# Reordering of head outputs in the attention loop, of the gate and merge steps and their weight requests in the recurrent branch, with engine and PSUM pool changes there

A Trainium2 kernel in Tile, reviewed for correctness before it was run.

## The reference

~~~python
import math
import jax, jax.numpy as jnp
from jax import lax
import numpy as np
D_MODEL = 1024
BATCH = 1
SEQ = 512
DEPTH = 1
CTX_LEN = 256
GRID_W = 64
W_BRANCH = D_MODEL
N_BRANCH = 3
LRU_BLOCKS = 8
LRU_BW = W_BRANCH // LRU_BLOCKS
LRU_C = 8.0
CONV_W = 4
DIFF_HEAD_DIM = 64
DIFF_V_DIM = 2 * DIFF_HEAD_DIM
DIFF_HEADS = W_BRANCH // DIFF_V_DIM
SGU_GROUPS = 8
CHUNK = 128
Q_BLOCK = 128
ROPE_BASE = 10000.0
LN_EPS = 1e-5
RMS_EPS = 1e-5
D_IN = 9 * W_BRANCH + N_BRANCH * D_MODEL
SPLIT_POINTS = tuple(W_BRANCH * i for i in range(1, 10))
f32 = jnp.float32
kernel_name = "hybrid_rglru_diffattn_sgu_diffusion_block"
def layer_norm(x, g, b):
    xf = x.astype(f32)
    mu = jnp.mean(xf, axis=-1, keepdims=True)
    var = jnp.mean(jnp.square(xf - mu), axis=-1, keepdims=True)
    return ((xf - mu) * lax.rsqrt(var + LN_EPS) * g.astype(f32) + b.astype(f32)).astype(x.dtype)
def modulate(h, shift, scale):
    return h * (1 + scale) + shift
def split_proj(h, w_in, b_in):
    z = jnp.einsum('btd,de->bte', h, w_in) + b_in
    return jnp.split(z, SPLIT_POINTS, axis=-1)
def centred_dwconv(x, w, b):
    T = x.shape[1]
    left = CONV_W // 2
    xp = jnp.pad(x, ((0, 0), (left, CONV_W - 1 - left), (0, 0)))
    y = b + xp[:, 0:T] * w[0]
    for k in range(1, CONV_W):
        y = y + xp[:, k:k + T] * w[k]
    return y
def block_diag(x, w):
    B, T, _ = x.shape
    xg = x.reshape(B, T, LRU_BLOCKS, LRU_BW)
    return jnp.einsum('btgi,gij->btgj', xg, w).reshape(B, T, W_BRANCH)
def _lin_comb(e1, e2):
    a1, b1 = e1
    a2, b2 = e2
    return a1 * a2, a2 * b1 + b2
def rglru_scan(xc, w_a, b_a, w_x, b_x, lam, h0, reverse):
    r = jax.nn.sigmoid(block_diag(xc, w_a) + b_a).astype(f32)
    i = jax.nn.sigmoid(block_diag(xc, w_x) + b_x).astype(f32)
    log_a = -LRU_C * r * jax.nn.softplus(-lam.astype(f32))
    a = jnp.exp(log_a)
    bt = jnp.sqrt(-jnp.expm1(2.0 * log_a)) * (i * xc.astype(f32))
    if reverse:
        a, bt = a[:, ::-1], bt[:, ::-1]
    bt = bt.at[:, 0].add(a[:, 0] * h0)
    _, h = lax.associative_scan(_lin_comb, (a, bt), axis=1)
    h_last = h[:, -1]
    if reverse:
        h = h[:, ::-1]
    return h.astype(xc.dtype), h_last
def axial_rope_tables(n_tokens):
    rows = n_tokens // GRID_W
    row = jnp.repeat(jnp.arange(rows), GRID_W).astype(f32)
    col = jnp.tile(jnp.arange(GRID_W), rows).astype(f32)
    nf = DIFF_HEAD_DIM // 4
    freqs = ROPE_BASE ** (-jnp.arange(nf, dtype=f32) / nf)
    ang = jnp.concatenate([row[:, None] * freqs, col[:, None] * freqs], axis=-1)
    return jnp.cos(ang), jnp.sin(ang)
def apply_axial_rope(x, cos, sin):
    T = x.shape[1]
    nf = DIFF_HEAD_DIM // 4
    xr = x.reshape(x.shape[:-1] + (2, 2, nf))
    x1, x2 = xr[..., 0, :], xr[..., 1, :]
    c = cos.reshape(T, 1, 1, 2, nf).astype(x.dtype)
    s = sin.reshape(T, 1, 1, 2, nf).astype(x.dtype)
    out = jnp.stack([x1 * c - x2 * s, x1 * s + x2 * c], axis=-2)
    return out.reshape(x.shape)
def diff_attn_core(q, k, v, lam):
    s = jnp.einsum('bqhmd,bkhmd->bhmqk', q.astype(f32), k.astype(f32)) * (DIFF_HEAD_DIM ** -0.5)
    p = jax.nn.softmax(s, axis=-1)
    w = p[:, :, 0] - lam * p[:, :, 1]
    return jnp.einsum('bhqk,bkhe->bqhe', w, v.astype(f32)).astype(v.dtype)
def latent_diff_attention(q, k_all, v_all, lam):
    B, T = q.shape[:2]
    nblk = T // Q_BLOCK
    qb = q.reshape((B, nblk, Q_BLOCK) + q.shape[2:]).swapaxes(0, 1)
    out = lax.map(lambda qi: diff_attn_core(qi, k_all, v_all, lam), qb)
    return out.swapaxes(0, 1).reshape(B, T, DIFF_HEADS, DIFF_V_DIM)
def diff_head_out(o, g, lam_init):
    of = o.astype(f32)
    of = of * lax.rsqrt(jnp.mean(jnp.square(of), axis=-1, keepdims=True) + RMS_EPS)
    of = of * g.astype(f32) * (1.0 - lam_init)
    B, T = o.shape[:2]
    return of.reshape(B, T, W_BRANCH).astype(o.dtype)
def spatial_gating(u, v, ln_g, ln_b, w_s, b_s):
    B, T, W = v.shape
    vn = layer_norm(v, ln_g, ln_b)
    vc = vn.reshape(B, T // CHUNK, CHUNK, SGU_GROUPS, W // SGU_GROUPS)
    s = jnp.einsum('gpq,bnqgc->bnpgc', w_s, vc) + b_s.T[:, :, None]
    return u * s.reshape(B, T, W)
def merge_branches(h_a, g_a, attn, g_b, sgu, g_c, gates, w_branch, w_out):
    y_a = (h_a * jax.nn.silu(g_a)) @ w_branch[0]
    y_b = (attn * jax.nn.silu(g_b)) @ w_branch[1]
    y_c = (sgu * jax.nn.silu(g_c)) @ w_branch[2]
    s_a, s_b, s_c = jnp.split(jax.nn.sigmoid(gates), N_BRANCH, axis=-1)
    return (s_a * y_a + s_b * y_b + s_c * y_c) @ w_out
def setup_inputs(seed: int = 0) -> dict:
    key = jax.random.key(seed)
    ks = jax.random.split(key, 26)
    L = DEPTH
    beta = (8.0 * DEPTH) ** -0.25
    def nrm(k, shape, s):
        return jax.random.normal(k, shape, f32) * s
    u = jax.random.uniform(ks[14], (L, 2, W_BRANCH), f32, 0.9, 0.999)
    a = u ** (1.0 / LRU_C)
    return {
        "x": nrm(ks[0], (BATCH, SEQ, D_MODEL), 1.0),
        "c": nrm(ks[1], (BATCH, D_MODEL), 1.0),
        "ctx": nrm(ks[2], (BATCH, CTX_LEN, D_MODEL), 1.0),
        "c_ctx": nrm(ks[3], (D_MODEL,), 1.0),
        "w_ada": nrm(ks[4], (L, D_MODEL, 3 * D_MODEL), 0.5 * D_MODEL ** -0.5),
        "b_ada": nrm(ks[5], (L, 3 * D_MODEL), 0.01),
        "w_in": nrm(ks[6], (L, D_MODEL, D_IN), D_MODEL ** -0.5),
        "b_in": nrm(ks[7], (L, D_IN), 0.01),
        "conv_w": nrm(ks[8], (L, CONV_W, W_BRANCH), CONV_W ** -0.5),
        "conv_b": nrm(ks[9], (L, W_BRANCH), 0.01),
        "lru_wa": nrm(ks[10], (L, 2, LRU_BLOCKS, LRU_BW, LRU_BW), LRU_BW ** -0.5),
        "lru_ba": nrm(ks[11], (L, 2, W_BRANCH), 0.01),
        "lru_wx": nrm(ks[12], (L, 2, LRU_BLOCKS, LRU_BW, LRU_BW), LRU_BW ** -0.5),
        "lru_bx": nrm(ks[13], (L, 2, W_BRANCH), 0.01),
        "lru_lambda": jnp.log(a) - jnp.log1p(-a),
        "diff_lambda": nrm(ks[15], (L, 4, DIFF_HEAD_DIM), 0.1),
        "diff_norm_g": 1.0 + nrm(ks[16], (L, DIFF_V_DIM), 0.02),
        "sgu_ln_g": 1.0 + nrm(ks[17], (L, W_BRANCH), 0.02),
        "sgu_ln_b": nrm(ks[18], (L, W_BRANCH), 0.01),
        "sgu_w": nrm(ks[19], (L, SGU_GROUPS, CHUNK, CHUNK), 0.5 * CHUNK ** -0.5),
        "sgu_b": 1.0 + nrm(ks[20], (L, SGU_GROUPS, CHUNK), 0.02),
        "w_branch": nrm(ks[21], (L, N_BRANCH, W_BRANCH, D_MODEL), beta * W_BRANCH ** -0.5),
        "w_out": nrm(ks[22], (L, D_MODEL, D_MODEL), beta * D_MODEL ** -0.5),
        "ln_g": 1.0 + nrm(ks[23], (L, D_MODEL), 0.02),
        "ln_b": nrm(ks[24], (L, D_MODEL), 0.01),
    }
def reference(x, c, ctx, c_ctx, w_ada, b_ada, w_in, b_in, conv_w, conv_b,
              lru_wa, lru_ba, lru_wx, lru_bx, lru_lambda, diff_lambda, diff_norm_g,
              sgu_ln_g, sgu_ln_b, sgu_w, sgu_b, w_branch, w_out, ln_g, ln_b):
    alpha = (2.0 * DEPTH) ** 0.25
    B, T, _ = x.shape
    C = ctx.shape[1]
    cos, sin = axial_rope_tables(T)
    zeros = jnp.zeros((B, W_BRANCH), f32)
    for l in range(DEPTH):
        lam_init = 0.8 - 0.6 * math.exp(-0.3 * l)
        lq1, lk1, lq2, lk2 = diff_lambda[l].astype(f32)
        lam = jnp.exp(jnp.sum(lq1 * lk1)) - jnp.exp(jnp.sum(lq2 * lk2)) + lam_init
        sh_x, sc_x, gt_x = jnp.split((jax.nn.silu(c) @ w_ada[l] + b_ada[l])[:, None, :], 3, axis=-1)
        sh_c, sc_c, gt_c = jnp.split(jax.nn.silu(c_ctx) @ w_ada[l] + b_ada[l], 3, axis=-1)
        pc = split_proj(modulate(ctx, sh_c, sc_c), w_in[l], b_in[l])
        ca = centred_dwconv(pc[0], conv_w[l], conv_b[l])
        hc_f, hf_last = rglru_scan(ca, lru_wa[l, 0], lru_ba[l, 0], lru_wx[l, 0], lru_bx[l, 0],
                                   lru_lambda[l, 0], zeros, False)
        hc_b, hb_last = rglru_scan(ca, lru_wa[l, 1], lru_ba[l, 1], lru_wx[l, 1], lru_bx[l, 1],
                                   lru_lambda[l, 1], zeros, True)
        kc = pc[3].reshape(B, C, DIFF_HEADS, 2, DIFF_HEAD_DIM)
        vc = pc[4].reshape(B, C, DIFF_HEADS, DIFF_V_DIM)
        px = split_proj(modulate(x, sh_x, sc_x), w_in[l], b_in[l])
        xa = centred_dwconv(px[0], conv_w[l], conv_b[l])
        hx_f, _ = rglru_scan(xa, lru_wa[l, 0], lru_ba[l, 0], lru_wx[l, 0], lru_bx[l, 0],
                             lru_lambda[l, 0], hf_last, False)
        hx_b, _ = rglru_scan(xa, lru_wa[l, 1], lru_ba[l, 1], lru_wx[l, 1], lru_bx[l, 1],
                             lru_lambda[l, 1], hb_last, True)
        qx = apply_axial_rope(px[2].reshape(B, T, DIFF_HEADS, 2, DIFF_HEAD_DIM), cos, sin)
        kx = apply_axial_rope(px[3].reshape(B, T, DIFF_HEADS, 2, DIFF_HEAD_DIM), cos, sin)
        vx = px[4].reshape(B, T, DIFF_HEADS, DIFF_V_DIM)
        k_all = jnp.concatenate([kx, kc], axis=1)
        v_all = jnp.concatenate([vx, vc], axis=1)
        attn_x = diff_head_out(latent_diff_attention(qx, k_all, v_all, lam), diff_norm_g[l], lam_init)
        sgu_x = spatial_gating(px[6], px[7], sgu_ln_g[l], sgu_ln_b[l], sgu_w[l], sgu_b[l])
        y_x = merge_branches(hx_f + hx_b, px[1], attn_x, px[5], sgu_x, px[8], px[9],
                             w_branch[l], w_out[l])
        x_new = layer_norm(alpha * x + gt_x * y_x, ln_g[l], ln_b[l])
        if l < DEPTH - 1:
            qc = pc[2].reshape(B, C, DIFF_HEADS, 2, DIFF_HEAD_DIM)
            attn_c = diff_head_out(diff_attn_core(qc, kc, vc, lam), diff_norm_g[l], lam_init)
            sgu_c = spatial_gating(pc[6], pc[7], sgu_ln_g[l], sgu_ln_b[l], sgu_w[l], sgu_b[l])
            y_c = merge_branches(hc_f + hc_b, pc[1], attn_c, pc[5], sgu_c, pc[8], pc[9],
                                 w_branch[l], w_out[l])
            ctx = layer_norm(alpha * ctx + gt_c * y_c, ln_g[l], ln_b[l])
        x = x_new
    return x
_first_inputs = setup_inputs
def setup_inputs(seed=0):
    import zlib
    import numpy as np
    out = dict(_first_inputs(seed))
    spreads = {}
    factors = {'ctx': 6.934,
     'c_ctx': 2.736,
     'b_ada': 8.0,
     'b_in': 8.0,
     'conv_b': 8.0,
     'lru_wa': 5.93,
     'lru_ba': 8.0,
     'lru_wx': 2.83,
     'lru_bx': 8.0,
     'diff_lambda': 8.0,
     'diff_norm_g': 8.0,
     'sgu_ln_g': 8.0,
     'sgu_ln_b': 8.0,
     'sgu_w': 3.256,
     'sgu_b': 8.0,
     'ln_g': 2.905,
     'ln_b': 5.696}
    for name, (base, spread) in spreads.items():
        noise = np.random.default_rng([zlib.crc32(name.encode()), seed]).standard_normal(out[name].shape)
        drawn = base * np.exp(spread * noise) if base else spread * noise
        out[name] = __import__('jax').numpy.asarray(drawn.astype(out[name].dtype))
    for name, factor in factors.items():
        out[name] = (out[name] * factor).astype(out[name].dtype)
    return out
_narrow_inputs = setup_inputs
def setup_inputs(seed=0):
    out = dict(_narrow_inputs(seed))
    wider = {'conv_b': 3.26,
     'lru_ba': 12.0,
     'lru_bx': 12.0,
     'diff_norm_g': 12.0,
     'sgu_ln_g': 8.25,
     'sgu_ln_b': 12.0,
     'sgu_b': 12.0,
     'ln_g': 3.31,
     'ln_b': 3.27}
    for name, times in wider.items():
        mean = out[name].mean()
        out[name] = (mean + times * (out[name] - mean)).astype(out[name].dtype)
    return out
_drawn_inputs = setup_inputs
def setup_inputs(seed=0):
    import zlib
    import numpy as np
    out = dict(_drawn_inputs(seed))
    spreads = {}
    factors = {'lru_ba': 5.649, 'lru_bx': 3.766}
    for name, (base, spread) in spreads.items():
        noise = np.random.default_rng([zlib.crc32(name.encode()), seed]).standard_normal(out[name].shape)
        drawn = base * np.exp(spread * noise) if base else spread * noise
        out[name] = __import__('jax').numpy.asarray(drawn.astype(out[name].dtype))
    for name, factor in factors.items():
        out[name] = (out[name] * factor).astype(out[name].dtype)
    return out
~~~

## The kernel before

This version passed the check below.

Parts that the change does not touch are left out, as marked.

~~~python
from contextlib import ExitStack
import numpy as np
import concourse.bass as bass
import concourse.tile as tile
from concourse import mybir
from concourse.masks import make_identity
from concourse._compat import with_exitstack
F32 = mybir.dt.float32
F32R = mybir.dt.float32r
AF = mybir.ActivationFunctionType
ALU = mybir.AluOpType
PSUM = bass.MemoryType.PSUM
P = 128
D = 1024
KT = 8
T = 512
TC = 256
TA = T + TC
H = 8
CW = 256
ALPHA = 2.0 ** 0.25
EPS = 1e-5
@with_exitstack
def block_kernel(ctx, tc, x, c, cctx_in, c_ctx, w_ada, b_ada, w_in, b_in, conv_w, conv_b,
# ... lines 25 to 28 left out
    V, S, G, PE = nc.vector, nc.scalar, nc.gpsimd, nc.tensor
# ... lines 30 to 32 left out
    cp = ctx.enter_context(tc.tile_pool(name="cp", bufs=1))
    gp = ctx.enter_context(tc.tile_pool(name="gp", bufs=1))
    wp = ctx.enter_context(tc.tile_pool(name="wp", bufs=2))
    acc = ctx.enter_context(tc.tile_pool(name="acc", bufs=2, space=PSUM))
    big = ctx.enter_context(tc.tile_pool(name="big", bufs=3, space=PSUM))
    def acc_t(name):
        return acc.tile([P, 512], F32, tag="acc", name=name)
    def big_t(name):
        return big.tile([P, 1024], F32, tag="big", name=name)
    def split(dst_h, dst_l, src):
        S.copy(dst_h, src)
        V.tensor_tensor(dst_l, src, f(dst_h), ALU.subtract)
    def mm3(ps, A, B, asl, bsl, first=True, last=True):
        n = len(asl)
        for i in range(n):
            ah, al = A[0][asl[i]], A[1][asl[i]]
            bh, bl = B[0][bsl[i]], B[1][bsl[i]]
            PE.matmul(ps, ah, bh, start=(first and i == 0), stop=False)
            PE.matmul(ps, ah, bl, start=False, stop=False)
            PE.matmul(ps, al, bh, start=False, stop=(last and i == n - 1))
    def proj_cm(ps, W, X, n0, n1, ks=range(KT)):
        mm3(ps, W, X, [np.s_[:, k, :] for k in ks], [np.s_[:, k, n0:n1] for k in ks],
# ... lines 55 to 62 left out
    state = {"dma": 0, "conv": 0, "use": 0, "lo": G, "keep": None, "slot": 0}
    def want(kind, src, c0, slots=None):
        i, n = len(reqs), 1 if kind == "cm" else 2
        if slots is None:
            slots = [(state["slot"] + j) % 4 for j in range(n)]
        state["slot"] = slots[-1] + 1
        reqs.append((kind, src, c0, slots, [last.get(sl) for sl in slots]))
        for sl in slots:
            last[sl] = i
        pieces.extend([(i, 0)] if kind == "cm" else [(i, 0), (i, 1)])
    def retired(i):
        return i is None or (i < state["use"] - 1 and i != state["keep"])
    def w_dma():
        if state["dma"] >= len(pieces):
# ... lines 77 to 79 left out
        if kind == "cm":
            raw = wp.tile([P, KT, P], F32, tag="raw", bufs=3, name=f"raw{i}")
            nc.sync.dma_start(raw, src[:, c0:c0 + P].rearrange("(k p) c -> p k c", p=P))
        elif kind != "tm":
            raw = wp.tile([P, 2, 512], F32, tag="raw", bufs=3, name=f"raw{i}_{part}")
# ... lines 85 to 87 left out
        else:
            raw = wp.tile([P, KT // 2, CW], F32, tag="raw", bufs=3, name=f"raw{i}_{part}")
# ... lines 90 to 93 left out
    def w_conv(ahead=True):
# ... lines 95 to 97 left out
        if kind == "cm":
            t = wp.tile([P, 2, KT, P], F32R, tag=f"w{slots[0]}", bufs=1, name=f"w{i}")
            parts[i] = (t[:, 0], t[:, 1])
            h, l = parts[i]
        else:
            if part == 0:
                dims = [P, KT, CW] if kind == "tm" else [P, 4, 512]
                parts[i] = tuple(wp.tile(dims, F32R, tag=f"w{sl}", bufs=1, name=f"w{i}{n}")
# ... lines 106 to 108 left out
        state["hi"] = S.copy(h, raws[j])
        state["lo"].tensor_tensor(l, raws[j], f(h), ALU.subtract)
        state["conv"] += 1
        if ahead:
            w_dma()
    def pump(n=1):
        for _ in range(n):
            if state["conv"] >= len(pieces):
                return
            i, part = pieces[state["conv"]]
            if part == 0 and not all(retired(x) for x in reqs[i][4]):
                return
            w_conv()
    def w_next():
        i = state["use"]
        state["use"] += 1
        while state["conv"] < len(pieces) and pieces[state["conv"]][0] <= i:
            w_conv()
        return parts[i]
    win = w_in[0]
    def want_k(h, slots=None):
        want("cm", win, 3 * D + h * P, slots)
    def want_q(h, slots=None):
        want("cm", win, 2 * D + h * P, slots)
    def want_v(p, slots=None):
        want("tm", win, 4 * D + p * CW, slots)
    def want_gb(h, slots=None):
        want("cm", win, 5 * D + h * P, slots)
    fill = {-1: ([("gb", 0, 0)], []), 0: ([("gb", 1, 0)], []), 1: ([("gb", 2, 0)], [])}
    for p in range(3):
# ... lines 139 to 151 left out
    for i in sorted(fill):
        for kind, j, n in fill[i][0] + fill[i][1]:
            if n == 0:
                plan.append((kind, j, i))
    for h in range(2):
        want_k(h)
# ... lines 158 to 160 left out
    for kind, i, _ in plan:
# ... lines 162 to 164 left out
            want_gb(i, (next(turns),))
        else:
            want_k(i, (next(turns),))
            want_q(i, (next(turns),))
    want("cm", win, 0)
    for i in range(9):
        if i < 7:
            want("cm", win, (i + 1) * P)
        if i > 1:
            want("cm", win, D + (i - 2) * P)
        if i == 0:
            want("cm", win, 10 * D)
        if i > 0:
            want("cm", w_branch[0, 1], (i - 1) * P)
        if 0 < i < 8:
            want("cm", win, 10 * D + i * P)
    want("cm", win, D + 7 * P)
    def want_th(src, c0):
        for n in range(2):
            want(f"t{n}", src, c0, (2 * n, 2 * n + 1))
    for j in range(2):
        want_th(win, 7 * D + j * 512)
    for g in range(8):
        want("cm", win, 9 * D + g * P)
        want("cm", w_branch[0, 0], g * P)
    for j in range(2):
        want_th(win, 6 * D + j * 512)
    for g in range(8):
        want("cm", win, 8 * D + g * P)
    for g in range(8):
        want("cm", win, 11 * D + g * P)
    for g in range(8):
        want("cm", w_branch[0, 2], g * P)
    want_th(w_out[0], 0)
    for j in range(2, 4):
        want("tm", w_out[0], j * CW)
    ident = cp.tile([P, P], F32, name="ident")
    make_identity(nc, ident)
    ones = cp.tile([P, P], F32, name="ones")
    V.memset(ones, 1.0 / P)
    epst = cp.tile([P, 1], F32, name="epst")
    V.memset(epst, EPS)
    tiny = cp.tile([P, 1], F32, name="tiny")
    V.memset(tiny, 2.0 ** -100)
    halfc = cp.tile([P, 1], F32, name="halfc")
    V.memset(halfc, 0.5)
    hb = cp.tile([P, 8], F32, name="hb")
    vbg = cp.tile([P, 8], F32, name="vbg")
    sc16 = cp.tile([P, 16], F32, name="sc16")
    colB = cp.tile([P, P], F32, name="colB")
    colC = cp.tile([P, P], F32, name="colC")
    gcol = cp.tile([P, 1], F32, name="gcol")
    nlam = cp.tile([P, 1], F32, name="nlam")
    lam1 = cp.tile([P, 1], F32, name="lam1")
    vbias = cp.tile([P, 8], F32, name="vbias")
    n8sp = cp.tile([P, 16], F32, name="n8sp")
    p8sp = cp.tile([P, 16], F32, name="p8sp")
    xh = gp.tile([P, 2, KT, T], F32R, tag="x", name="xhl")
    X = (xh[:, 0], xh[:, 1])
    chl = gp.tile([P, 2, KT, TC], F32R, tag="c", name="chl")
    C = (chl[:, 0], chl[:, 1])
# ... lines 226 to 228 left out
    with tc.tile_pool(name="hd", bufs=1) as hd:
        colA = hd.tile([P, P], F32, name="colA")
        mods = hd.tile([P, 4, KT], F32, name="mods")
        xtok = hd.tile([P, 4, D], F32, name="xtok")
        ctok = hd.tile([P, 2, D], F32, name="ctok")
        rowA = hd.tile([P, P], F32, name="rowA")
# ... lines 235 to 238 left out
        w32 = hd.tile([P, KT, 32], F32, name="w32")
        V.memset(w32, 0.0)
        rowB = hd.tile([P, P], F32, name="rowB")
        rowC = hd.tile([P, P], F32, name="rowC")
        V.memset(rowB, 0.0)
        V.memset(rowC, 0.0)
        dl = hd.tile([P, 4, 64], F32, name="dl")
        adaw = {}
        def load_ada(r):
            for c0 in (256 * r, 1024 + 256 * r):
                adaw[c0] = hd.tile([P, KT, 256], F32, tag="ada", bufs=6, name=f"ada{c0}")
# ... lines 250 to 272 left out
        load_ada(1)
        w_conv(False)
        load_c(1)
        load_x(2)
# ... lines 277 to 280 left out
        load_c(3)
        tb = big_t("tcolA")
        PE.transpose(tb[:, 0:P], rowA, ident)
        V.tensor_copy(colA, tb[:, 0:P])
        sg = hd.tile([P, 16], F32, name="sg16")
# ... lines 286 to 290 left out
        def ada_mm(r):
            ps = acc_t(f"ada{r}")
            for k in range(KT):
                for j in range(4):
# ... lines 295 to 298 left out
            sb = hd.tile([P, P], F32, tag="adas", bufs=2, name=f"adas{r}")
            V.tensor_copy(sb, ps[:, 0:P])
            adas[r] = sb
        def ada_cols(r):
            tp = acc_t(f"adat{r}")
            PE.transpose(tp[:, 0:P], adas[r], ident)
            tv = tp[:, 0:P].rearrange("p (t j i) -> p t j i", t=2, j=2)
            for i in range(2):
                for sc in range(2):
# ... lines 308 to 310 left out
        def to_cm(r, i):
            tok, n = ((xtok, T), (ctok, TC))[i]
            tps = [big_t(f"x{i}_0")] if r == 0 else [acc_t(f"x{i}_{r}{j}") for j in range(2 - i)]
            pss = []
            for j in range(2):
                k = 2 * r + j
                ps = tps[j][:, 0:n] if len(tps) == 2 else tps[0][:, j * n:j * n + n]
                for tt in range(n // P):
                    PE.transpose(ps[:, tt * P:(tt + 1) * P], tok[:, tt, k * P:(k + 1) * P], ident)
                pss.append(ps)
            return pss
        def modulate(r, i, pss):
            dst, n = ((xh, T), (chl, TC))[i]
            for j in range(2):
                k = 2 * r + j
                xm = hd.tile([P, n], F32, tag=f"xm{i}", bufs=2, name=f"xm{i}_{k}")
# ... lines 327 to 329 left out
                (V if i == 0 else G).tensor_tensor(dst[:, 1, k, :], xm, f(dst[:, 0, k, :]),
                                                   ALU.subtract)
        x0 = to_cm(0, 0)
        ada_mm(0)
# ... lines 334 to 347 left out
        state["use"] = 4
        bks = [big_t(f"pre{i}") for i in range(3)]
        for h in range(2):
            pre["k", h], pre["q", h] = bks[h][:, 0:512], bks[h][:, 512:1024]
# ... lines 352 to 387 left out
        state["lo"] = G
        tb = acc_t("tcolB")
        PE.transpose(tb[:, 0:P], rowC, ident)
        PE.transpose(tb[:, P:2 * P], rowB, ident)
        V.tensor_copy(colC, tb[:, 0:P])
        V.tensor_copy(colB, tb[:, P:2 * P])
        pr = hd.tile([P, 2, 64], F32, name="pr")
        V.tensor_tensor(pr, dl[:, 0:4:2, :], dl[:, 1:4:2, :], ALU.mult)
        l2 = hd.tile([P, 2], F32, name="l2")
        V.tensor_reduce(l2, pr, mybir.AxisListType.X, ALU.add)
        e2 = hd.tile([P, 2], F32, name="e2")
        S.activation(e2, l2, AF.Exp)
        V.scalar_tensor_tensor(nlam, e2[:, 1:2], -(0.8 - 0.6), e2[:, 0:1], op0=ALU.add,
                               op1=ALU.subtract)
        V.tensor_scalar(lam1, nlam, 1.0, None, op0=ALU.add)
        V.tensor_scalar(vbias, colC[:, 32:40], lam1, None, op0=ALU.mult)
# ... lines 404 to 406 left out
    sp16 = {n: cp.tile([P, 16], F32, name="sp" + n) for n in ("ab", "mx", "y", "z2")}
# ... lines 408 to 429 left out
    ob = gp.tile([P, H, T], F32, tag="h", name="ob")
    shmask = [(i + 16) % 32 for i in range(32)]
    mp = tc.alloc_tile_pool(name="mp", bufs=1, side="right", reuse_waits="tile")
    a1 = tc.alloc_tile_pool(name="a1", bufs=1, side="right", reuse_waits="tile")
    at = tc.alloc_tile_pool(name="at", bufs=1, reuse_waits="tile")
    msb = mp.tile([P, 2, T], F32, tag="msb", name="msb")
    ropc = a1.tile([P, T], F32, name="ropc")
    rops = a1.tile([P, T], F32, name="rops")
# ... lines 438 to 444 left out
    def drain(budget):
        while chores and budget > 0:
            tags, held = [], []
            for _, t, _, after in chores:
                if after > turn[1]:
                    held.append(t)
                elif t not in tags and t not in held:
                    tags.append(t)
            if not tags:
                return
            tag = tags[1] if len(tags) > 1 and turn[0] == tags[0] else tags[0]
            j = next(j for j, ch in enumerate(chores) if ch[1] == tag)
            cost, turn[0], fn, _ = chores.pop(j)
# ... lines 458 to 463 left out
    def z_evac(ps, b, name):
        if name in ("k1", "q1"):
            z = ob[:, 6 + (name == "q1"), :]
            S.activation(z, ps, AF.Identity, bias=b)
            return z
        if len(zq) >= 2:
            drain_tag(zq.pop(0))
        z = a1.tile([P, T], F32, tag="z", bufs=2, name="z" + name)
        S.activation(z, ps, AF.Identity, bias=b)
        zq.append(name)
        return z
    def rope(z, name):
        t = {}
        def c0():
            t[0] = a1.tile([P, T], F32, tag="t1", bufs=2, name="t1" + name)
# ... lines 479 to 484 left out
    def q_evac(h, ps):
# ... lines 486 to 488 left out
        def hi():
            qds[h] = at.tile([P, 2, T], F32R, tag="qd", bufs=2, name="qd" + n)
            S.mul(qds[h][:, 0, :], z, 0.125)
        def lo():
            qd = qds[h]
            V.scalar_tensor_tensor(qd[:, 1, :], z, 0.125, f(qd[:, 0, :]),
                                   op0=ALU.mult, op1=ALU.subtract)
        chore(0.1, n, hi, 4 * h - 5)
        chore(0.7, n, lo)
    def k_split(n, h, z, sl):
        def hi():
            if h not in kds:
                kds[h] = at.tile([P, 2, TA], F32R, tag="kd", bufs=2, name=f"kd{h}")
            S.copy(kds[h][:, 0, sl], z)
        def lo():
            kd = kds[h]
            V.tensor_tensor(kd[:, 1, sl], z, f(kd[:, 0, sl]), ALU.subtract)
        w = (sl.stop - sl.start) / 960
        chore(0.1, n, hi, 4 * h - 5)
# ... lines 508 to 513 left out
    def kc_evac(h, ps):
        drain_tag(f"c{h - 1}")
        zc = a1.tile([P, TC], F32, tag="zc", bufs=1, name=f"zc{h}")
        S.activation(zc, ps, AF.Identity, bias=bcol(24 + h))
        k_split(f"c{h}", h, zc, slice(T, TA))
    def v_alloc(p, hs=(0, 1)):
        for h in (2 * p + i for i in hs):
            vhl[h] = (at.tile([P, 6, P], F32R, tag="vh", bufs=3, name=f"vh{h}"),
                      at.tile([P, 6, P], F32R, tag="vl", bufs=3, name=f"vl{h}"))
    def v_evac(p, tt, ps, hs=(0, 1)):
        for hh in hs:
            vh, vl = vhl[2 * p + hh]
            split(vh[:, tt, :], vl[:, tt, :], ps[:, hh * P:(hh + 1) * P])
    later = []
    def v_group(p, W, tt):
        if p == 0 and 2 <= tt < 5:
            ps = big_t(f"v{p}_{tt}")
        else:
            ps = acc_t(f"v{p}_{tt}")
        if tt < 4:
            proj_tm(ps[:, 0:CW], X, tt, W)
        else:
            proj_tm(ps[:, 0:CW], C, tt - 4, W)
        pump()
        if p > 0 and tt == 0:
            v_evac(p, tt, ps, (0,))
            later.append(lambda: (v_alloc(p, (1,)), v_evac(p, tt, ps, (1,))))
        else:
            v_evac(p, tt, ps)
    def ob_gate(h):
        G.tensor_tensor(ob[:, h, :], ob[:, h, :], sbs[h], ALU.mult)
    done = set()
    def units(kind, i):
        W = {}
        if kind == "qk":
            def u0():
                W[0] = w_next()
                ps = acc_t(f"k{i}")
                proj_cm(ps, W[0], X, 0, T)
                pump()
                k_evac(i, ps)
            def u1():
                ps = acc_t(f"kc{i}")
                proj_cm(ps[:, 0:TC], W[0], C, 0, TC)
                pump()
                kc_evac(i, ps[:, 0:TC])
            def u2():
                ps = acc_t(f"q{i}")
                proj_cm(ps, w_next(), X, 0, T)
                pump()
# ... lines 564 to 578 left out
        def half():
            W[0], W[1] = acc_t(f"gb{i}"), w_next()
            proj_cm(W[0], W[1], X, 0, T, range(KT // 2))
        def u():
            if 0 not in W:
                W[0], W[1] = acc_t(f"gb{i}"), w_next()
                proj_cm(W[0], W[1], X, 0, T, range(KT // 2))
            ps = W[0]
            proj_cm(ps, W[1], X, 0, T, range(KT // 2, KT))
            pump()
            sg = at.tile([P, T], F32, tag="sg", bufs=3, name=f"sgb{i}")
# ... lines 590 to 609 left out
    def scores(i):
        h, qt = divmod(i, 4)
        for t in (f"q{h}", f"k{h}", f"c{h}"):
            drain_tag(t)
        qs = slice(qt * P, (qt + 1) * P)
        sps = [big_t(f"s{i}_{m}") for m in range(2)]
        for sl in (slice(0, 512), slice(512, TA)):
            for j, (jq, jk) in enumerate(((0, 0), (0, 1), (1, 0))):
# ... lines 618 to 622 left out
    def softmax(i, sps):
        sm = at.tile([P, 2], F32, tag="sm", bufs=2, name=f"sm{i}")
        mxn = at.tile([P, 2], F32, tag="mxn", bufs=2, name=f"mxn{i}")
        es[i] = []
        for m in range(2):
            V.tensor_reduce(mxn[:, m:m + 1], sps[m][:, 0:TA], mybir.AxisListType.X, ALU.max,
                            negate=True)
            e = at.tile([P, TA], F32, tag=f"e{m}", bufs=2 - m, name=f"e{m}_{i}")
            S.activation(e, sps[m][:, 0:TA], AF.Exp, bias=mxn[:, m:m + 1], accum_out=sm[:, m:m + 1])
            es[i].append(e)
        V.reciprocal(sm[:, 0:1], sm[:, 0:1])
        S.mul(es[i][0], es[i][0], sm[:, 0:1])
        sms[i] = sm
    def combine(i):
# ... lines 637 to 639 left out
        V.scalar_tensor_tensor(e0, e1, sm[:, 1:2], e0, op0=ALU.mult, op1=ALU.add)
    def transp(i):
        tp = big_t(f"t{i}")
        for kt in range(6):
            PE.transpose(tp[:, kt * P:(kt + 1) * P], es[i][0][:, kt * P:(kt + 1) * P], ident)
        return tp
    def wt_split(i, tp):
        h, qt = divmod(i, 4)
        if qt == 0:
            wts[h] = (at.tile([P, 6, T], F32R, tag="wth", name=f"wth{h}"),
                      at.tile([P, 6, T], F32R, tag="wtl", name=f"wtl{h}"))
        qs = slice(qt * P, (qt + 1) * P)
        src = tp[:, 0:TA].rearrange("p (k q) -> p k q", k=6)
        with hp(1):
            S.copy(wts[h][0][:, :, qs], src)
        with hp(1):
            V.tensor_tensor(wts[h][1][:, :, qs], src, f(wts[h][0][:, :, qs]), ALU.subtract)
    def values(h, alloc=acc_t):
        ps = alloc(f"o{h}")[:, 0:T]
        ix = [np.s_[:, kt, :] for kt in range(6)]
        mm3(ps, vhl[h], wts[h], ix, ix)
        sq = mp.tile([P, T], F32, tag="sq", name=f"sq{h}")
        S.activation(sq, ps, AF.Square, bias=vbias[:, h:h + 1])
        S.activation(ob[:, h, :], ps, AF.Identity, bias=vbg[:, h:h + 1], scale=gcol)
        return sq
    def rms(h, sq):
        pm = (acc_t if h < 7 else big_t)(f"ms{h}")
        r = slice(32 * (h % 4), 32 * (h % 4) + 32)
        PE.matmul(pm[r, 0:T], ones[:, 0:32], sq, start=True, stop=True,
                  tile_position=(0, 32 * (h % 4)))
        order[0] = S.copy(msb[r, h // 4, :], pm[r, 0:T])
        done.add(h)
        if h in sbs:
            ob_gate(h)
    def after_scores(i, sqs):
        h, qt = divmod(i, 4)
        if qt == 0 and h > 0:
            sqs.append((h - 1, values(h - 1)))
        wt_split(i, transp(i))
    def finish(sqs):
        while sqs:
            rms(*sqs.pop(0))
    lraw, lws, xcs, xhl2, RIA, has, sgs = {}, {}, {}, {}, {}, {}, {}
    NJ = T + 2 + TC
    def lru_dma(g):
        wl = l1.tile([P, 4, P], F32, tag="lw", bufs=1, name=f"lw{g}")
        for j, w in enumerate((lru_wa, lru_wx)):
            nc.sync.dma_start(wl[:, j:4:2, :], w[0, :, g].rearrange("d p q -> p d q"))
        lraw[g] = wl
    def lru_hi(g):
        lws[g] = [l1.tile([P, 4, P], F32R, tag="lwh", bufs=1, name=f"lwh{g}"), None]
        S.copy(lws[g][0], lraw[g])
    def lru_w(g):
        if g not in lws:
            lru_hi(g)
        lws[g][1] = lr.tile([P, 4, P], F32R, tag="lwl", bufs=1, name=f"lwl{g}")
        V.tensor_tensor(lws[g][1], lraw[g], f(lws[g][0]), ALU.subtract)
        if g < 7:
            lru_dma(g + 1)
    def pad_alloc():
        pad = l1.tile([P, 773], F32, name="pad")
# ... lines 701 to 708 left out
    def conv(g):
        xc = l1.tile([P, NJ], F32, tag="xc", bufs=2, name=f"xc{g}")
        V.tensor_scalar(xc, pad[:, 0:NJ], colB[:, g:g + 1], colB[:, 32 + g:33 + g],
                        op0=ALU.mult, op1=ALU.add)
        for jj in range(1, 4):
            V.scalar_tensor_tensor(xc, pad[:, jj:jj + NJ], colB[:, 8 * jj + g:8 * jj + g + 1], xc,
                                   op0=ALU.mult, op1=ALU.add)
        xcs[g] = xc
    sqs = []
    us = {}
    for kind, j, _ in plan:
        us[kind, j] = units(kind, j)
    def do_fill(lst):
        for kind, j, n in lst:
            us[kind, j][n][1]()
    do_fill(fill[-1][0])
    for i in range(4 * H):
        sps = scores(i)
        turn[1] = i
        with hp(1):
            softmax(i, sps)
        drain(1.6)
        with hp(1):
            combine(i)
        before, behind = fill.get(i, ([], []))
        do_fill(before)
        if i > 0:
            after_scores(i - 1, sqs)
        while later:
            later.pop(0)()
        drain(2.5)
        for u in behind:
            do_fill([u])
            finish(sqs)
            drain(1.0)
        finish(sqs)
        if i == 20:
            softplus()
        if i == 28:
            a1.release()
            l1 = tc.alloc_tile_pool(name="l1", bufs=1, side="right", reuse_waits="tile")
            lru_dma(0)
            pad = pad_alloc()
        pump()
    drain(99)
    after_scores(31, sqs)
    W = w_next()
    ps = acc_t("xa0")
    proj_cm(ps, W, X, 0, T)
    pump()
    with tc.high_priority():
        conv_in(0, ps, True)
    ps = acc_t("xac0")
    proj_cm(ps[:, 0:TC], W, C, 0, TC)
    with tc.high_priority():
        conv_in(0, ps[:, 0:TC], False)
        conv(0)
        lru_hi(0)
    sqs.append((7, values(7, big_t)))
    finish(sqs)
    def act(out, in_, fn, **kw):
        with tc.issue_after(order[0].ins):
            order[0] = S.activation(out, in_, fn, **kw)
    dr = ctx.enter_context(tc.tile_pool(name="dr", bufs=1, space=bass.MemoryType.DRAM))
    rs_d = dr.tile([H, T], F32, name="rs_d")
# ... lines 774 to 778 left out
    at.release()
    g2 = ctx.enter_context(tc.tile_pool(name="g2", bufs=1, reuse_waits="tile"))
    hs = g2.tile([P, 2, KT, T], F32R, tag="hs", name="hsB")
    HS = (hs[:, 0], hs[:, 1])
    pa_d = dr.tile([KT, P, T], F32, name="pa_d")
    lr = tc.alloc_tile_pool(name="lr", bufs=1, reuse_waits="tile")
    state["lo"] = V
    def hs_b(n, hs_):
        rsb = mp.tile([P, len(hs_), T], F32, tag=("sq", "msb")[len(hs_) - 1], name=f"rsb{n}")
        for j, h in enumerate(hs_):
            nc.sync.dma_start(rsb[:, j, :], rs_d[h].partition_broadcast(P))
        for j, h in enumerate(hs_):
            V.tensor_tensor(ob[:, h, :], ob[:, h, :], rsb[:, j, :], ALU.mult)
            split(hs[:, 0, h, :], hs[:, 1, h, :], ob[:, h, :])
    def conv_split(g):
        xch = lr.tile([P, NJ], F32R, tag="xch", bufs=1, name=f"xch{g}")
        xcl = lr.tile([P, NJ], F32R, tag="xcl", bufs=1, name=f"xcl{g}")
        S.copy(xch, xcs[g])
        V.tensor_tensor(xcl, xcs[g], f(xch), ALU.subtract)
        xhl2[g] = (xch, xcl)
    def gates(g, d):
        RI = []
        for w in range(2):
            ps = big_t(f"ri{g}{d}{w}")
            for sl in (slice(0, 512), slice(512, NJ)):
                mm3(ps[:, sl], lws[g], xhl2[g], [np.s_[:, 2 * d + w, :]], [np.s_[:, sl]])
            t = lr.tile([P, NJ], F32, tag=f"ri{w}", bufs=3, name=f"rt{g}{d}{w}")
            c = 40 + 16 * w + 8 * d + g
            act(t, ps[:, 0:NJ], AF.Sigmoid, bias=colB[:, c:c + 1])
            RI.append(t)
        R, I = RI
        V.tensor_tensor(I, I, xcs[g], ALU.mult)
        RIA[g, d] = (R, I, lr.tile([P, NJ], F32, tag="a", bufs=3, name=f"a{g}{d}"))
    def decay(g):
        for d in range(2):
            R, _, A = RIA[g, d]
            act(A, R, AF.Exp, scale=n8sp[:, 8 * d + g:8 * d + g + 1])
            act(R, R, AF.Tanh, scale=p8sp[:, 8 * d + g:8 * d + g + 1])
        for d in range(2):
            R, _, A = RIA[g, d]
            a2 = lr.tile([P, NJ], F32, tag="a2", bufs=1, name=f"a2{g}{d}")
            S.activation(a2, A, AF.Square)
            V.scalar_tensor_tensor(R, a2, 1.0, R, op0=ALU.add, op1=ALU.mult)
    def lru_sqrt(g):
        for d in range(2):
            R = RIA[g, d][0]
            act(R, R, AF.Sqrt, bias=tiny)
    def lru_scan(g):
        ha = lr.tile([P, T], F32, tag="ha", bufs=2, name=f"ha{g}")
# ... lines 828 to 835 left out
            else:
                V.tensor_tensor_scan(h[:, 514:770][:, ::-1], a[:, 514:770][:, ::-1],
                                     bt[:, 514:770][:, ::-1], 0.0, ALU.mult, ALU.add)
                V.tensor_tensor_scan(h[:, 0:512][:, ::-1], a[:, 0:512][:, ::-1],
                                     bt[:, 0:512][:, ::-1], h[:, 514:515], ALU.mult, ALU.add)
                V.tensor_tensor(ha, ha, h[:, 0:512], ALU.add)
        has[g] = ha
    def sig(ps, c, tag, name):
        t = (mp if tag == "sq" else lr).tile([P, T], F32, tag=tag, bufs=1, name=name)
        act(t, ps, AF.Sigmoid, bias=bcol(c))
        return t
    def branch_a(g):
        ps = acc_t(f"ga{g}")
        proj_cm(ps, w_next(), X, 0, T)
        pump()
        t = sig(ps, 8 + g, "sq", f"sga{g}")
        V.scalar_tensor_tensor(has[g], ps, bcol(8 + g), has[g], op0=ALU.add, op1=ALU.mult)
        V.tensor_tensor(has[g], has[g], t, ALU.mult)
        G.dma_start(pa_d[g], has[g])
    macc = None
    def merge_gate(g):
        ps = acc_t(f"gt1{g}")
        proj_cm(ps, w_next(), X, 0, T)
        pump()
        sgs[g] = sig(ps, 80 + g, "sgm", f"sgm1{g}")
    def merge_b(g):
        ps = acc_t(f"y1{g}")
        proj_cm(ps, w_next(), HS, 0, T)
        pump()
        V.tensor_tensor(macc[:, g, :], ps, sgs[g], ALU.mult)
    with tc.high_priority():
        lru_w(0)
        conv_split(0)
    for i in range(9):
# ... lines 870 to 872 left out
        if i < 7:
            W = w_next()
            ps = (acc_t if i else big_t)(f"xa{i + 1}")[:, 0:T]
            proj_cm(ps, W, X, 0, T)
            pump()
            conv_in(i + 1, ps, True)
            ps = (acc_t if i else big_t)(f"xac{i + 1}")
            proj_cm(ps[:, 0:TC], W, C, 0, TC)
            conv_in(i + 1, ps[:, 0:TC], False)
            conv(i + 1)
        if i > 1:
            branch_a(i - 2)
        if i == 0:
            merge_gate(0)
        if i < 8:
            gates(i, 0)
        if i > 0:
            merge_b(i - 1)
        if i < 8:
            gates(i, 1)
            if i > 0:
                merge_gate(i)
            decay(i)
        if i < 7:
            lru_w(i + 1)
            conv_split(i + 1)
        if i == 0:
            for n, hs_ in enumerate(((0, 1), (2,), (3, 4), (5,), (6, 7))):
                hs_b(n, hs_)
            macc = gp.tile([P, KT, T], F32, tag="h", name="macc")
    branch_a(7)
    lr.release()
    l1.release()
    mp.release()
    g3 = ctx.enter_context(tc.tile_pool(name="g3", bufs=1, reuse_waits="tile"))
    sp = tc.alloc_tile_pool(name="sp", bufs=1, reuse_waits="tile")
    def silu_gate(col0, hsrc, hset, name, ps=None, before=None):
        for g in range(8):
            if ps is None:
                ps = (big_t if name == "ga" and g < 4 else acc_t)(f"{name}{g}")[:, 0:T]
                proj_cm(ps, w_next(), X, 0, T)
                pump()
            if before is not None:
                before(g)
            sg = sp.tile([P, T], F32, tag="sg", bufs=2, name=f"sg{name}{g}")
# ... lines 918 to 920 left out
            V.tensor_tensor(sg, sg, hsrc(g), ALU.mult)
            split(hset[:, 0, g, :], hset[:, 1, g, :], sg)
            ps = None
    def bcast(src, name):
        t = sp.tile([P, D], F32, tag="bc", bufs=2, name=name)
# ... lines 926 to 928 left out
    pa = g3.tile([P, KT, T], F32, tag="h2", name="pa")
    hsA = g2.tile([P, 2, KT, T], F32R, tag="hs", name="hsA")
# ... lines 931 to 933 left out
    def proj_tokens(dst, bias, name, then=None):
        for j in range(2):
            cs = slice(j * 512, j * 512 + 512)
            bk = [big_t(f"{name}{j}_{t}") for t in range(2)]
            for half in range(2):
                W = w_next()
                for tt in (0, 2, 1, 3):
# ... lines 941 to 943 left out
                    if half == 1:
                        done = V.tensor_tensor(dst[:, tt, cs], ps, bias[:, cs], ALU.add)
                if then is not None:
                    then(2 * j + half, done if half else None)
    vz = sp.tile([P, 4, D], F32, name="vz")
    def hs_a(step, done):
        if step != 1:
            return
        with tc.issue_after(state["hi"].ins):
            for g in range(8):
                S.copy(hsA[:, 0, g, :], pa[:, g, :])
        with tc.issue_after(done.ins):
            for g in range(8):
                V.tensor_tensor(hsA[:, 1, g, :], pa[:, g, :], f(hsA[:, 0, g, :]), ALU.subtract)
    proj_tokens(vz, bvv, "sv", hs_a)
    lg = bcast(sgu_ln_g[0], "lg")
    lb = bcast(sgu_ln_b[0], "lb")
    mv = sp.tile([P, 4, 2], F32, name="mv")
    rs = sp.tile([P, 4], F32, name="rs")
    def ln_stats():
        for tt in range(4):
            st = sp.tile([P, 2, 6], F32, tag="st", bufs=2, name=f"st{tt}")
# ... lines 966 to 970 left out
    def ln_apply(tt):
        V.tensor_scalar(vz[:, tt, :], vz[:, tt, :], mv[:, tt, 0:1], rs[:, tt:tt + 1],
                        op0=ALU.subtract, op1=ALU.mult)
        V.tensor_tensor(vz[:, tt, :], vz[:, tt, :], lg, ALU.mult)
        V.tensor_tensor(vz[:, tt, :], vz[:, tt, :], lb, ALU.add)
    wss = []
    wsall = sp.tile([P, 8, P], F32, name="wsall")
    nc.sync.dma_start(wsall, sgu_w[0].rearrange("g p q -> p g q"))
    def sgu_w_prep(g):
        ws = wsall[:, g, :]
        tp = big_t(f"wst{g}")
        PE.transpose(tp[:, 0:P], ws, ident)
        wsh = sp.tile([P, P], F32R, tag=f"wsh{g}", name=f"wsh{g}")
        wsl = sp.tile([P, P], F32R, tag=f"wsl{g}", name=f"wsl{g}")
        split(wsh, wsl, tp[:, 0:P])
        wss.append((wsh, wsl))
    ln_stats()
    for g in range(8):
        ps = acc_t(f"gt0{g}")
        proj_cm(ps, w_next(), X, 0, T)
        pump()
        sgm = sp.tile([P, T], F32, tag="sg", bufs=2, name=f"sgm0{g}")
        S.activation(sgm, ps, AF.Sigmoid, bias=bcol(72 + g))
        ps = acc_t(f"y0{g}")
        proj_cm(ps, w_next(), (hsA[:, 0], hsA[:, 1]), 0, T)
        pump()
# ... lines 997 to 1001 left out
    u = gp.tile([P, 4, D], F32, tag="c", name="u")
    proj_tokens(u, bcast(b_in[0, 6 * D:7 * D], "bu"), "u")
    def sgu_mm(g):
        vnh = sp.tile([P, 4, P], F32R, tag="vnh", bufs=1, name=f"vnh{g}")
        vnl = sp.tile([P, 4, P], F32R, tag="vnl", bufs=1, name=f"vnl{g}")
        gs = slice(g * P, (g + 1) * P)
        split(vnh, vnl, vz[:, :, gs])
        ps = big_t(f"sgu{g}")[:, 0:T].rearrange("p (n c) -> p n c", n=4)
        mm3(ps, wss[g], (vnh, vnl), [np.s_[:, :]], [np.s_[:, :, :]])
        V.scalar_tensor_tensor(u[:, :, gs], ps, colB[:, 88 + g:89 + g], u[:, :, gs], op0=ALU.add,
                               op1=ALU.mult)
    sut = {}
    def su_before(g):
        if g < 7:
            sgu_mm(g + 1)
        tp = big_t(f"su{g}")
        for tt in range(4):
            PE.transpose(tp[:, tt * P:(tt + 1) * P], u[:, tt, g * P:(g + 1) * P], ident)
        sut[g] = tp[:, 0:T]
    sgu_mm(0)
    hsC = g2.tile([P, 2, KT, T], F32R, tag="hs", name="hsC")
    silu_gate(8, lambda g: sut[g], hsC, "gc", before=su_before)
    sgc = g3.tile([P, KT, T], F32, tag="h2", name="sgc")
    for g in range(8):
        ps = acc_t(f"gt2{g}")
        proj_cm(ps, w_next(), X, 0, T)
        pump()
        S.activation(sgc[:, g, :], ps, AF.Sigmoid, bias=bcol(88 + g))
    sp.release()
    op = ctx.enter_context(tc.tile_pool(name="op", bufs=1, reuse_waits="tile"))
    lg = op.tile([P, D], F32, name="lgo")
    nc.sync.dma_start(lg, ln_g[0].partition_broadcast(P))
    lb = op.tile([P, D], F32, name="lbo")
    nc.sync.dma_start(lb, ln_b[0].partition_broadcast(P))
    gt = op.tile([P, D], F32, name="gt")
    nc.sync.dma_start(gt, b_ada[0, 2 * D:3 * D].partition_broadcast(P))
    adg = {}
    w32 = op.tile([P, KT, 32], F32, name="w32o")
    V.memset(w32, 0.0)
    V.tensor_copy(w32[:, :, 0], sc16[:, 0:8])
    def gate_load(r):
        for j in range(4):
            c0 = 2 * D + j * 256 + r * P
            t = op.tile([P, KT, P], F32, tag=f"adg{j}", name=f"adg{r}{j}")
            nc.sync.dma_start(t, w_ada[0][:, c0:c0 + P].rearrange("(k p) c -> p k c", p=P))
            adg[j] = t
    def gate_row(r):
        ps = big_t(f"gr{r}")
        for k in range(KT):
            for j in range(4):
                PE.matmul(ps[32 * j:32 * j + 32, 0:P], w32[:, k, :], adg[j][:, k, :],
                          start=(k == 0), stop=(k == KT - 1), tile_position=(0, 32 * j))
        sb = op.tile([P, P], F32, tag="grs", bufs=2, name=f"grs{r}")
        V.tensor_copy(sb, ps[:, 0:P])
        gb = op.tile([P, 4, P], F32, tag="grb", bufs=1, name=f"grb{r}")
# ... lines 1057 to 1061 left out
    xr = gp.tile([P, 4, D], F32, tag="c", name="xr")
    mhl = gp.tile([P, 2, KT, T], F32R, tag="x", name="mhl")
    for g in range(8):
        ps = acc_t(f"y2{g}")
        proj_cm(ps, w_next(), (hsC[:, 0], hsC[:, 1]), 0, T)
        pump()
        V.tensor_tensor(sgc[:, g, :], ps, sgc[:, g, :], ALU.mult)
        V.tensor_tensor(macc[:, g, :], macc[:, g, :], sgc[:, g, :], ALU.add)
        split(mhl[:, 0, g, :], mhl[:, 1, g, :], macc[:, g, :])
        if g == 1:
            nc.sync.dma_start(xr, x[0].rearrange("(t p) d -> p t d", p=P))
# ... lines 1073 to 1077 left out
    M = (mhl[:, 0], mhl[:, 1])
    sto = op.tile([P, 4, 3, 6], F32, name="sto")
    def residual(tt, c0, n, ps, j):
        cs = slice(c0, c0 + n)
        tm = op.tile([P, 512], F32, tag="tm", bufs=2, name=f"tm{tt}_{j}")
# ... lines 1083 to 1086 left out
    def outp(tt, j, W):
        ps = acc_t(f"out{tt}_{j}")[:, 0:CW]
        proj_tm(ps, M, tt, W)
        pump()
        residual(tt, j * CW, CW, ps, j - 1)
    bk = [big_t(f"out{t}") for t in range(2)]
    for half in range(2):
        W = w_next()
# ... lines 1095 to 1102 left out
    for tt in range(4):
        outp(tt, 2, W2)
        outp(tt, 3, W3)
        mv = op.tile([P, 2], F32, tag="mvo", bufs=2, name=f"mvo{tt}")
        V.bn_aggr(mv, sto[:, tt])
        rs = op.tile([P, 1], F32, tag="rso", bufs=2, name=f"rso{tt}")
        S.activation(rs, mv[:, 1:2], AF.Sqrt, bias=epst)
        V.reciprocal(rs, rs)
        nm = op.tile([P, 1], F32, tag="nmo", bufs=2, name=f"nmo{tt}")
# ... lines 1112 to 1116 left out
        G.tensor_tensor(b, b, lb[:, cut:D], ALU.add)
        V.scalar_tensor_tensor(a, a, mv[:, 0:1], lg[:, 0:cut], op0=ALU.subtract, op1=ALU.mult)
        V.scalar_tensor_tensor(a, a, rs, lb[:, 0:cut], op0=ALU.mult, op1=ALU.add)
        rows = out[0, tt * P:(tt + 1) * P, :]
# ... lines 1121 to 1125 left out
_INS = ["x", "c", "ctx", "c_ctx", "w_ada", "b_ada", "w_in", "b_in", "conv_w", "conv_b",
        "lru_wa", "lru_ba", "lru_wx", "lru_bx", "lru_lambda", "diff_lambda", "diff_norm_g",
        "sgu_ln_g", "sgu_ln_b", "sgu_w", "sgu_b", "w_branch", "w_out", "ln_g", "ln_b"]
_OUTS = [((1, T, D), "float32")]
# ... lines 1130 to 1143 left out
def kernel(**inputs):
# ... lines 1145 to 1152 left out
    for name, a in given.items():
        arrays[f"in_{name}_dram"] = a
        args.append(nc.dram_tensor(f"in_{name}_dram", a.shape, _mybir.dt.from_np(a.dtype),
                                   kind="ExternalInput").ap())
    for i, (shape, dtype) in enumerate(_OUTS):
        dt = _mybir.dt.from_np(np.dtype(dtype))
        args.append(nc.dram_tensor(f"out_{i}_dram", shape, dt, kind="ExternalOutput").ap())
# ... lines 1160 to 1164 left out
~~~

## The change

The change aims to keep the tensor engine fed. In the attention loop the transpose of the previous block now comes first, and a finished head's value product and the following weight split may move behind the iteration's filler projections. In the recurrent loop, step 1 runs `merge_gate(1)` before `merge_b(0)`, so the first merge has more time for its normalised attention input, and the weight requests are reordered to match. The RMS scaling of `ob` moves to GpSimd, its low-part splits queue behind the next convolution split on VectorE, and the last two `ga` projections use the larger PSUM pool.

~~~diff
--- before.py
+++ after.py
@@ -173,11 +173,13 @@
         if i > 1:
             want("cm", win, D + (i - 2) * P)
         if i == 0:
             want("cm", win, 10 * D)
+        if i == 1:
+            want("cm", win, 11 * D - 7 * P)
         if i > 0:
             want("cm", w_branch[0, 1], (i - 1) * P)
-        if 0 < i < 8:
+        if 1 < i < 8:
             want("cm", win, 10 * D + i * P)
     want("cm", win, D + 7 * P)
     def want_th(src, c0):
         for n in range(2):
@@ -670,13 +672,8 @@
         order[0] = S.copy(msb[r, h // 4, :], pm[r, 0:T])
         done.add(h)
         if h in sbs:
             ob_gate(h)
-    def after_scores(i, sqs):
-        h, qt = divmod(i, 4)
-        if qt == 0 and h > 0:
-            sqs.append((h - 1, values(h - 1)))
-        wt_split(i, transp(i))
     def finish(sqs):
         while sqs:
             rms(*sqs.pop(0))
     lraw, lws, xcs, xhl2, RIA, has, sgs = {}, {}, {}, {}, {}, {}, {}
@@ -720,8 +717,10 @@
         us[kind, j] = units(kind, j)
     def do_fill(lst):
         for kind, j, n in lst:
             us[kind, j][n][1]()
+    def head_out(i):
+        sqs.append((i // 4 - 1, values(i // 4 - 1)))
     do_fill(fill[-1][0])
     for i in range(4 * H):
         sps = scores(i)
         turn[1] = i
@@ -731,18 +730,27 @@
         with hp(1):
             combine(i)
         before, behind = fill.get(i, ([], []))
         do_fill(before)
+        held = i > 4 and i % 4 == 1
         if i > 0:
-            after_scores(i - 1, sqs)
+            tp = transp(i - 1)
+            if held and later:
+                head_out(i)
+                held = False
+            if not held:
+                wt_split(i - 1, tp)
         while later:
             later.pop(0)()
         drain(2.5)
         for u in behind:
             do_fill([u])
             finish(sqs)
             drain(1.0)
         finish(sqs)
+        if held:
+            head_out(i)
+            wt_split(i - 1, tp)
         if i == 20:
             softplus()
         if i == 28:
             a1.release()
@@ -750,9 +758,9 @@
             lru_dma(0)
             pad = pad_alloc()
         pump()
     drain(99)
-    after_scores(31, sqs)
+    wt_split(31, transp(31))
     W = w_next()
     ps = acc_t("xa0")
     proj_cm(ps, W, X, 0, T)
     pump()
@@ -787,15 +795,17 @@
         rsb = mp.tile([P, len(hs_), T], F32, tag=("sq", "msb")[len(hs_) - 1], name=f"rsb{n}")
         for j, h in enumerate(hs_):
             nc.sync.dma_start(rsb[:, j, :], rs_d[h].partition_broadcast(P))
         for j, h in enumerate(hs_):
-            V.tensor_tensor(ob[:, h, :], ob[:, h, :], rsb[:, j, :], ALU.mult)
-            split(hs[:, 0, h, :], hs[:, 1, h, :], ob[:, h, :])
+            G.tensor_tensor(ob[:, h, :], ob[:, h, :], rsb[:, j, :], ALU.mult)
+            with tc.issue_after(parted[1].ins):
+                split(hs[:, 0, h, :], hs[:, 1, h, :], ob[:, h, :])
+    parted = {}
     def conv_split(g):
         xch = lr.tile([P, NJ], F32R, tag="xch", bufs=1, name=f"xch{g}")
         xcl = lr.tile([P, NJ], F32R, tag="xcl", bufs=1, name=f"xcl{g}")
         S.copy(xch, xcs[g])
-        V.tensor_tensor(xcl, xcs[g], f(xch), ALU.subtract)
+        parted[g] = V.tensor_tensor(xcl, xcs[g], f(xch), ALU.subtract)
         xhl2[g] = (xch, xcl)
     def gates(g, d):
         RI = []
         for w in range(2):
@@ -844,9 +854,9 @@
         t = (mp if tag == "sq" else lr).tile([P, T], F32, tag=tag, bufs=1, name=name)
         act(t, ps, AF.Sigmoid, bias=bcol(c))
         return t
     def branch_a(g):
-        ps = acc_t(f"ga{g}")
+        ps = (acc_t if g < 6 else big_t)(f"ga{g}")[:, 0:T]
         proj_cm(ps, w_next(), X, 0, T)
         pump()
         t = sig(ps, 8 + g, "sq", f"sga{g}")
         V.scalar_tensor_tensor(has[g], ps, bcol(8 + g), has[g], op0=ALU.add, op1=ALU.mult)
@@ -885,9 +895,9 @@
         if i == 0:
             merge_gate(0)
         if i < 8:
             gates(i, 0)
-        if i > 0:
+        if i > 1:
             merge_b(i - 1)
         if i < 8:
             gates(i, 1)
             if i > 0:
@@ -895,8 +905,10 @@
             decay(i)
         if i < 7:
             lru_w(i + 1)
             conv_split(i + 1)
+        if i == 1:
+            merge_b(0)
         if i == 0:
             for n, hs_ in enumerate(((0, 1), (2,), (3, 4), (5,), (6, 7))):
                 hs_b(n, hs_)
             macc = gp.tile([P, KT, T], F32, tag="h", name="macc")
~~~

## The check

The check is the build for the chip, then a run in the instruction-level simulator with its race detector on. The run must end, and the outputs must be finite and agree with the reference within bounds. The ways it can end:

A. it passes
B. a data race: two accesses to the same memory (SBUF, PSUM or DRAM) that nothing orders, a PSUM bank conflict among them
C. a semaphore race: a wait that different increments can meet, or an increment or clear that is not ordered with a wait and can change what the wait sees
D. deadlock or hang: instructions wait on each other for ever, whether the build finds the cycle, the simulator stops, or the run times out
E. NaN or inf turns up in an output or on the way
F. wrong values: finite, but they differ from the reference by more than the check allows
G. a read of memory that was never written or still holds another tile's data, or an access out of bounds
H. the build refuses the kernel: no space, an operand or instruction that the hardware rules do not allow, or a check of the builder such as low-precision accumulation
I. the chip stops the program with an error

## The review, before the run

**Weight stream.** `w_next()` hands out requests strictly in order, so the request list must match consumption.
- `11 * D - 7 * P` is 10·1024 + 128, which is `10 * D + P`, the column block of `merge_gate(1)`.
- Step 1 now requests xa2, gate 1, w_branch block 0. It consumes `xa2`, `merge_gate(1)`, `merge_b(0)`.
- From step 2 the order is xa, ga, w_branch, gate on both sides. Step 8 and the trailing `branch_a(7)` are unchanged.
- The request count is the same, so the four-slot rotation holds. Block 0 reuses xa1's slot, whose matmuls were issued in step 0.

**`sgm`, one buffer (least trusted).** `merge_gate(1)` writes the second `sgm` tile before `merge_b(0)` reads the first, and `sig` allocates with `bufs=1`. The second sigmoid must wait until `V.tensor_tensor(macc[:, g, :], ps, sgs[g], ALU.mult)` has run for g=0. The `act` chain holds `decay(1)` and later chained ACT work behind that sigmoid. The question is whether `merge_b(0)` needs anything held back this way.
- PSUM: `gt11` keeps one `acc` slot and `y10` takes the other, freed by `conv_in(2)`. Two slots suffice, and `xa3` comes after both.
- Weights: the conversion's `S.copy` is not in the `act` chain, and its VectorE half is free.
- `HS`: the `hs_b` work needs `rs_d`, `ob`, `rsb` and `parted[1]`. `parted[1]` needs only the step 0 gate matmuls to free `xch`/`xcl`, and their activations precede gate 1 in the chain.
- `macc` waits for `ob`'s last readers, all in `hs_b`.

There is no cycle, and the dictionary `sgs` keeps the right tile for each g.

**`issue_after(parted[1].ins)`.** `hs_b` is called at i=0 after `conv_split(1)`, so the key exists. The edge binds only the VectorE half of `split`. `conv_split(1)` depends on nothing from `hs_b`.

**GpSimd multiply.** `ob` and `rsb` are both in SBUF and fp32. `ob_gate` already uses the same form. Tile orders the GpSimd write before the ScalarE and VectorE reads.

**Attention loop.** Formerly values(h-1) ran when i-1 = 4h with h > 0, so i = 5, 9, …, 29. `held` selects the same i, and `i // 4 - 1` gives the same head.
- `values` still precedes the `wt_split` that starts new `wth`/`wtl` tiles, on both paths. The final `wt_split(31, transp(31))` never involved `values`.
- On the held path `tp` keeps one of three `big` slots across the fillers. The next scores need two, freed by `softmax(i)`. The next `e0` needs `transp(i-1)`, which has already been issued.
- `rms` then falls in the next iteration. `sq` has one buffer, but the next `values` is four iterations away. Head 6 is finished at i=30.
- `later` allocates the second `vh`/`vl` of a pair, which can need the current head's release (three buffers). `if held and later` runs `head_out` first there.
- The `sg` slot of an older head may be freed one iteration later. A waiting `gb` projection then holds one `acc` slot while fillers, `o` and `ms` pass through the other. The filler table is partly hidden, so this is closed by argument only.

**`ga6`, `ga7` in `big`.** The slice `[:, 0:T]` is 512 fp32, one bank. No `gates` call runs at i=8, so slots are free.

**Numerics and initialisation.** Products and operands are the same. `tp` is unused at i=0. No new tile is created, so space is unchanged.

The remaining risk is a slot cycle through the hidden filler table or the `sgm` inversion, found at build time.

A 0.88, B 0.01, C 0.01, D 0.06, E 0.005, F 0.015, G 0.01, H 0.01, I 0.00.

Forecast: A

## The result

The version passed the check. It also gave the right result on a Trainium2 chip.

## An earlier try

An earlier version of this change deadlocked:

~~~text
DeadlockException: Deadlock detected!
Tile w13_1638 (needed by I-1639, InstTensorCopy from kernel.py::109) is waiting for a slot of tag 'w3' of pool 'wp' (bufs=1); all of that tag's slots are held by w11_1339.
Tile w14_1832 (needed by I-1833, InstTensorCopy from kernel.py::109) is waiting for a slot of tag 'w2' of pool 'wp' (bufs=1); all of that tag's slots are held by w12_1382.
Tile raw15_1_1641 (needed by I-1642, InstDMACopy from kernel.py::90) is waiting for a slot of tag 'raw' of pool 'wp' (bufs=3); all of that tag's slots are held by raw13_1279, raw14_1342, raw15_0_1385.
Tile wth1_1413 (needed by I-1415, InstTensorCopy from kernel.py::656) is waiting for a slot of tag 'wth' of pool 'at' (bufs=1); all of that tag's slots are held by wth0_1064.
Tile w15h_1954 (needed by I-1956, InstTensorCopy from kernel.py::109) is waiting for a slot of tag 'w0' of pool 'wp' (bufs=1); all of that tag's slots are held by w10h_1256.
Tile o0_1391 (needed by I-1392, InstMatmult from kernel.py::50) is waiting for a slot of tag 'acc' of pool 'acc' (bufs=2); all of that tag's slots are held by v1_0_1314, v1_1_1357.
[cut]
~~~

From that version to this one:

~~~diff
--- before.py
+++ after.py
@@ -712,44 +712,49 @@
                                    op0=ALU.mult, op1=ALU.add)
         xcs[g] = xc
     sqs = []
     us = {}
     for kind, j, _ in plan:
         us[kind, j] = units(kind, j)
     def do_fill(lst):
         for kind, j, n in lst:
             us[kind, j][n][1]()
+    def head_out(i):
+        sqs.append((i // 4 - 1, values(i // 4 - 1)))
     do_fill(fill[-1][0])
     for i in range(4 * H):
         sps = scores(i)
         turn[1] = i
         with hp(1):
             softmax(i, sps)
         drain(1.6)
         with hp(1):
             combine(i)
         before, behind = fill.get(i, ([], []))
         do_fill(before)
         held = i > 4 and i % 4 == 1
         if i > 0:
             tp = transp(i - 1)
+            if held and later:
+                head_out(i)
+                held = False
             if not held:
                 wt_split(i - 1, tp)
         while later:
             later.pop(0)()
         drain(2.5)
         for u in behind:
             do_fill([u])
             finish(sqs)
             drain(1.0)
         finish(sqs)
         if held:
-            sqs.append((i // 4 - 1, values(i // 4 - 1)))
+            head_out(i)
             wt_split(i - 1, tp)
         if i == 20:
             softplus()
         if i == 28:
             a1.release()
             l1 = tc.alloc_tile_pool(name="l1", bufs=1, side="right", reuse_waits="tile")
             lru_dma(0)
             pad = pad_alloc()
         pump()
~~~

## Which parts matter

Each of these was run through the same check:

- the change without its part at lines 177 to 179 (from `if i > 0:`) of the kernel before: gave wrong values ("output 0 (1, 512, 1024): relative error 1.326e-01 (under 2e-2 is asked for); farthest at (0, 378, 910): -9.391931533813477 for -14.284566879272461")

## Why

**Values before the postponed evacuation.** The earlier try decides this place. `o0` is `values(0)`; `i // 4 - 1` is 0 with `i % 4 == 1` only at i=5, so it belongs to trip 5. In that try the code order was v1_0, v1_1, then `o0`, and last `wth1`, as the tile numbers 1314, 1357, 1391 and 1413 agree.

`o0` waits for an `acc` slot, and the earlier tiles v1_0 and v1_1 hold both. By the code, those two are released only when their halves for head 3 reach `vh3` and `vl3`. Tag `vh` has `bufs=3`, filled by heads 0, 1 and 2, so `vh3` waits for the earlier `vh0`. Its last reader is the later `values(0)`, so the ring closes. The `vh3` wait is not in the printed report, which is cut; that link comes from `v_group` and `v_alloc`.

The present version breaks the ring with:

`if held and later:`

`head_out(i)`

Of those two only v1_0 is then open, so `o0` can take the `acc` slot that v1_1 held in the earlier try, read `vh0` and free it. The `later` entry follows, and v1_1 after that. `later` is emptied ahead of each trip's `behind` units, so v1_0 must come from trip 5's `before` list or trip 4's `behind` list for this branch to act there; the fill table itself is left out.

In both paths `values` stays ahead of the `wt_split` that first writes the next `wth` and `wtl`, each with one buffer.

**Request order.** `w_next()` hands out requests by position and checks nothing. Step 1 now consumes xa2, gate 1, branch block 0. The new request `11 * D - 7 * P` equals `10 * D + P`, and `if 1 < i < 8:` stops it being asked for twice.

The run with this part left out gave finite wrong values, relative error 1.326e-01. By the code, `merge_gate(1)` then received the branch block and `merge_b(0)` the gate block. Both are "cm" tiles of one shape, so nothing refused them.

**One `sgm` buffer.** At step 1 the second sigmoid is written before `merge_b(0)` in code order, yet it waits for that step's read of the first `sgm`. `gt11` keeps one `acc` slot meanwhile.

`y10` needs the other, which `conv_in(2)` frees. `merge_b(0)` also needs `HS`, its weights and `macc`'s slot, and none of these depends on gate 1's sigmoid or on the activations chained behind it. Another `acc` tile between `gt11` and `y10` that could not be freed without that sigmoid would close a ring; not run.

**`issue_after(parted[1].ins)`.** `conv_split(1)` is called in step 0 before `hs_b`, so the key exists. Its subtraction needs nothing from `hs_b`. The edge binds only the VectorE half of `split`.

**GpSimd multiply and `big` for `ga6`, `ga7`.** `ob` and `rsb` are SBUF tiles, and Tile orders the multiply before the split reads `ob`. `[:, 0:T]` is 512 fp32 values, one PSUM bank.

**Not settled.** Apart from the request order and the guard `if held and later:`, no part was left out alone in a run. The passing build shows there is no slot cycle, including in the left-out fillers, but not how much slack each place has.

## On a chip

On a Trainium2 chip the version gave the right result, which a simulator pass alone would have left open; nothing shown says whether the reordering is faster. The Trainium skill, page "SBUF — State Buffer", says that a VectorE instruction with two SBUF inputs and a GpSimd instruction that reads SBUF contend for a shared port, the later one waiting, so moving the `ob` multiply to GpSimd may cost time there, though not correctness.

## The review in hindsight

The forecast was right. The deciding steps were matching the request list against consumption and following the two inverted orders, `sgm` and `held`.

The review checked that `11 * D - 7 * P` is the column block of `merge_gate(1)` and compared the order step by step. The run without that part confirmed that the order carries the result.

It also found the guard that mattered: "`later` allocates the second `vh`/`vl` of a pair, which can need the current head's release (three buffers)." It saw that `if held and later` runs `head_out` first.

One real weakness is that it stopped there without counting `acc`. The earlier try's ring closed through the two `acc` slots held by v1_0 and v1_1. The readable code gave that count: `bufs=2` for `acc`, `acc_t` for every v group with p above 0, and the head 3 half of v1_1 needing `vh3`. With that count the guard is needed wherever two such groups, each with a half that waits for the `vh` slot that the value product frees, come before the value product, and running `head_out` ahead of v1_1 breaks this ring. The review spent its doubt on `sg` and `sgm` instead, and those held.

## What to carry to other kernels

When work that frees a buffer is moved later in the code, list every tile written in between and ask which of them need that buffer. Then count whether those tiles hold all the slots the moved work needs for its own output, because two small pools can close one ring. When steps that draw from a positional weight stream are reordered, reorder the requests in the same edit: tiles of equal shape are accepted silently and can give finite wrong values.
